# A change to a kernel

A Trainium2 kernel in raw Bass. Each change is traced through the code before it is run; then its result is given, and at the end why.

## The inputs

From the reference program:

~~~python
D_MODEL = 1024
BATCH = 1
SEQ = 512
DEPTH = 2
DEC_BATCH = 8
DEC_SEQ = 8
PAST_LEN = 2048
PAGE_SIZE = 128
N_EVEN = (DEPTH + 1) // 2
N_ODD = DEPTH // 2
ALPHA = (2 * DEPTH) ** 0.25
BETA = (8 * DEPTH) ** -0.25
LN_EPS = 1e-5
RMS_EPS = 1e-6
F32 = jnp.float32
A_WIDTH = D_MODEL // 2
POOL_WINDOWS = (2, 4, 8, 16)
A_GROUPS = len(POOL_WINDOWS)
A_GROUP_DIM = A_WIDTH // A_GROUPS
POOL_BUF = max(POOL_WINDOWS) - 1
B_WIDTH = D_MODEL // 2
B_HEADS = 4
B_HEAD_DIM = B_WIDTH // B_HEADS
CHUNK = 128
EVEN_IN = A_WIDTH + 2 * B_WIDTH
C_WIDTH = D_MODEL // 2
C_HEAD_DIM = 64
C_HEADS = C_WIDTH // C_HEAD_DIM
C_DECAY_LORA = 64
C_ICLR_LORA = 64
C_GATE_LORA = 128
C_COLS = 3 * C_WIDTH + C_DECAY_LORA + C_ICLR_LORA + C_GATE_LORA
RWKV_GN_EPS = 64e-5
D_HEADS = 8
D_NOPE = 64
D_ROPE = 32
D_VDIM = 64
Q_LORA = 256
KV_LORA = 128
D_WIDTH = D_HEADS * D_VDIM
D_COLS = Q_LORA + KV_LORA + D_ROPE
ODD_IN = C_COLS + D_COLS
MLA_SCALE = (D_NOPE + D_ROPE) ** -0.5
ROPE_BASE = 10000.0
~~~

The reference program's inputs, by name, type and shape:

~~~text
x_prompt: float32 [1, 512, 1024]
x_sample: float32 [8, 8, 1024]
state_pool_buf: float32 [1, 8, 15, 512]
state_rwkv: float32 [1, 8, 8, 64, 64]
state_shift: float32 [1, 8, 1, 1792]
cache_ckv: float32 [1, 160, 128, 128]
cache_kpe: float32 [1, 160, 128, 32]
page_table: int32 [8, 16]
ln_g: float32 [2, 2, 1024]
ln_b: float32 [2, 2, 1024]
w_in_even: float32 [1, 1024, 1536]
pool_w: float32 [1, 4, 128, 128]
pool_scale: float32 [1, 512]
sgu_ln_g: float32 [1, 512]
sgu_ln_b: float32 [1, 512]
sgu_w: float32 [1, 4, 128, 128]
sgu_b: float32 [1, 4, 128]
w_out_even: float32 [1, 1024, 1024]
w_in_odd: float32 [1, 1024, 2208]
rwkv_mu: float32 [1, 1792]
rwkv_w0: float32 [1, 512]
rwkv_w2: float32 [1, 64, 512]
rwkv_a0: float32 [1, 512]
rwkv_a2: float32 [1, 64, 512]
rwkv_g2: float32 [1, 128, 512]
rwkv_kk: float32 [1, 512]
rwkv_ka: float32 [1, 512]
rwkv_rk: float32 [1, 512]
rwkv_gn_g: float32 [1, 512]
rwkv_gn_b: float32 [1, 512]
mla_gq: float32 [1, 256]
mla_gkv: float32 [1, 128]
mla_wuq: float32 [1, 256, 768]
mla_wuk: float32 [1, 8, 128, 64]
mla_wuv: float32 [1, 8, 128, 64]
w_out_odd: float32 [1, 1024, 1024]
w_router: float32 [1024, 16]
router_bias: float32 [16]
w_gate: float32 [2, 16, 1024, 256]
w_up: float32 [2, 16, 1024, 256]
w_down: float32 [2, 16, 256, 1024]
~~~

## The kernel

This version passes the check below. Parts that the changes do not touch are left out, as marked.

~~~python
from contextlib import ExitStack
import numpy as np
import concourse.bass as bass
from concourse import mybir
ALU = mybir.AluOpType
ACT = mybir.ActivationFunctionType
AX = mybir.AxisListType
F32 = mybir.dt.float32
P = 128
D_MODEL = 1024
KC = D_MODEL // P
SEQ = 512
# ... lines 13 to 16 left out
NT = len(ROWS)
# ... lines 18 to 40 left out
DECAY = float(np.exp(-0.5))
# ... lines 42 to 47 left out
def constant_table():
# ... lines 49 to 97 left out
    put("iota", np.tile(np.arange(N_EXP) - float(N_EXP), (P, 1)))
# ... lines 99 to 113 left out
LAYERS = 2
# ... lines 115 to 127 left out
    before = lambda *names: [(name, t - 1, 0) for name in names] if t > 0 else []
    after = lambda *names: halves(t + 1, *names)
# ... lines 130 to 137 left out
    before = lambda *names: [(name, t - 1, 0) for name in names]
# ... lines 139 to 191 left out
for layer in range(LAYERS):
# ... lines 193 to 255 left out
for layer in range(LAYERS):
# ... lines 257 to 375 left out
def program(nc, A, outs):
    ctx = ExitStack()
    with ctx:
# ... lines 379 to 432 left out
        ln_affine = sem("ln_affine")
        ln_scaled = sem("ln_scaled")
# ... lines 435 to 452 left out
        scattered = [sem(f"scattered{k}") for k in range(LAYERS)]
# ... lines 454 to 458 left out
        gathered = [[sem(f"gathered{k}{i}") for i in range(NT)] for k in range(LAYERS)]
# ... lines 460 to 540 left out
            def step(ins):
                count[0] += 1
                ins.then_inc(s, 1)
                eng.wait_ge(s, count[0])
# ... lines 545 to 591 left out
        s1 = view(work, o, NT)
# ... lines 593 to 734 left out
        oS = small[:, 4 * NS + P:4 * NS + 2 * P]
        peak = view(stat, 350, 8)
        rsum = view(stat, 358, 4)
        rinv = view(stat, 362, 4)
        off = view(stat, 366, 1)
        max5 = view(stat, 368, 4, 5)
        sum5 = view(stat, 388, 5)
        rinvS = view(stat, 394, 1)
        peakS = view(stat, 396, 1)
        ofpair = lambda n: bank(n, 2, NH, DEC_T)
        table = ctx.enter_context(nc.sbuf_tensor("table", [1, DEC_B * NPG], mybir.dt.int32))
        by_batch = nc.dram_tensor("by_batch", [DEC_B, P, 2, KEYS_W], F32).ap()
        def tok(tile):
            return slice(P * tile, P * tile + ROWS[tile])
        def store(eng, dst, src):
            n_stores[0] += 1
            eng.dma_start(dst, src).then_inc(stored, 16)
        block = ctx.enter_context(nc.Block())
        @block.sync
        def _(sp):
            def load(n, last_job):
                if last_job is not None:
                    take(sp, last_job)
                if BLOCKS[n][0][0] != "scratch":
                    sp.dma_start(slot(n, SLOT), A["stream"][ROW_AT[n]]).then_inc(slot_loaded[n % NSLOT], 16)
            def load_spare(layer, j):
                sp.dma_start(sparse_slot(layer, j, SLOT), A["stream"][ROW_AT[FIRST_EXPERT_BLOCK[layer] + j]])\
                    .then_inc(spare_loaded[layer][j % NSPARSE], 16)
            def load_xT(tile):
                sp.dma_start(xT[:, :, tok(tile)], A["xT"][:, KC * P * tile:KC * P * tile + KC * ROWS[tile]]
                             .rearrange("p (c t) -> p c t", c=KC)).then_inc(xT_loaded[tile], 16)
            load_xT(0)
            n = 0
            while n < len(BLOCKS):
                key = BLOCKS[n][0]
                if n == 2:
                    for tile in range(1, NT):
                        load_xT(tile)
                if n == 3:
                    sp.dma_start(const[:, :], A["const"]).then_inc(const_loaded, 16)
                if n == 5:
                    sp.dma_start(x_t[:, :], A["x"]).then_inc(x_loaded, 16)
                if key == ("scratch", 0):
                    sp.wait_ge(table_loaded, 16)
                    for b in range(DEC_B):
                        for i in range(NPG):
                            page = sp.value_load(table[0:1, b * NPG + i:b * NPG + i + 1], min_val=0,
                                                 max_val=A["pages"].shape[0] - 1)
                            sp.dma_start(by_batch[b, :, :, P * i:P * i + P],
                                         A["pages"][bass.ds(page, 1), :, :].rearrange("o p (w n) -> (o p) w n", w=2))\
                                .then_inc(batch_gathered[b], 16)
                            g, at = i // 4, NPG * P + P * (i % 4)
                            sp.dma_start(by_batch[b, D_ROPE * g:D_ROPE * g + D_ROPE, 0, at:at + P],
                                         A["pages_kpe"][bass.ds(page, 1), :, :].rearrange("o r n -> (o r) n"))\
                                .then_inc(batch_gathered[b], 16)
                if key[0] in ("w_gu", "w_down") and n - NSLOT >= FIRST_EXPERT_BLOCK[key[1]]:
                    layer = key[1]
                    rest = range(n, FIRST_EXPERT_BLOCK[layer] + 3 * N_EXP)
                    take(sp, job(f"{layer}.p{NT - 1}"))
                    for j in (NSLOT, NSLOT + 1):
                        load_spare(layer, j)
                    flag = is_crowded(sp, layer)
                    with sp.If(flag > 0):
                        for m in rest:
                            load(m, BLOCKS[m - NSLOT][1])
                    with sp.Else():
                        sp.wait_ge(scattered[layer], 32 * NT)
                        for i in range(2):
                            sp.wait_ge(xg_loaded[layer][i], 16)
                        for j in range(NSLOT + 2, 3 * N_EXP):
                            if j >= NSPARSE:
                                take(sp, ejob(layer, (j - NSPARSE) // 3, "D1" if (j - NSPARSE) % 3 == 2 else "GU"))
                            load_spare(layer, j)
                        first = job(f"{layer}.e0")
                        used = len(SPARSE_ORDER)
                        landed(sp, first + used - NBANK, NBANK)
                        for b in range(NBANK):
                            skipped = sum(1 for m in range(first + used, first + DENSE - 2 * NT) if m % NBANK == b)
                            sp.sem_inc(filled[b], skipped)
                            sp.sem_inc(emptied[b], skipped)
# ... lines 815 to 820 stand in the diff
                n += 1
        @block.gpsimd
        def _(pool):
            def ln_params(k):
                pool.dma_start(lnp[:, :], A["ln"][k].partition_broadcast(P)).then_inc(ln_loaded, 16)
            def pool_mixture(layer):
                pool.wait_ge(rows_cleared, 16)
                pool.wait_ge(early_rows, layer + 1)
                for tile in range(NT):
                    if tile == BATCHES[1][0]:
                        pool.wait_ge(rows_ready, layer + 1)
                    r = ROWS[tile]
                    for k in range(2):
                        pool.indirect_dma_start(
                            out=xrows, out_offset=bass.IndirectOffsetOnAxis(ap=rowi[0:r, 2 * tile + k:2 * tile + k + 1], axis=0),
                            in_=x[0:r, tile, :], in_offset=None).then_inc(scattered[layer], 16)
                flag = is_crowded(pool, layer)
                with pool.If(flag > 0):
                    pool.nop()
                with pool.Else():
                    for e in range(LAST_E):
                        landed(pool, ejob(layer, e, "D0"), 2)
                        pool.dma_start(yrows[P * e:P * e + P, :], yS[:, e % NYS, :]).then_inc(y_stored[layer][e % NYS], 16)
                    for i in range(NYS):
                        pool.wait_ge(y_stored[layer][i], 16 * ((LAST_E - 1 - i) // NYS + 1))
                    pool.wait_ge(last_cleared, 16)
                    for tile in range(NT):
                        r = ROWS[tile]
                        for k in range(2):
                            pool.indirect_dma_start(
                                out=yg[tile][k][0:r], out_offset=None, in_=yrows,
                                in_offset=bass.IndirectOffsetOnAxis(ap=rowi[0:r, 2 * tile + k:2 * tile + k + 1], axis=0))\
                                .then_inc(gathered[layer][tile], 16)
            def recurrence():
                pool.wait_ge(scaled_ready, 2 * NT)
                for tile in range(NT):
                    r = ROWS[tile]
                    d = of_tile[tile % 2]
                    for half in range(2):
                        one = c("ident64", r).unsqueeze(1).broadcast_to([r, 4, HD])
                        landed(pool, rec("bA", tile, half), 1)
                        pool.tensor_tensor(d["XA"][0:r, half], one, d["Nd"][0:r, half], ALU.subtract).then_inc(x0_ready, 1)
                    take(pool, rec("kA", tile, 1))
                    for a in (beta, kappa):
                        if tile < SAMPLE:
                            at = a[:, :, tok(tile)].rearrange("p j (c t) -> p j c t", c=2)
                            by = dec[:, :, 2 * tile:2 * tile + 2].unsqueeze(3).broadcast_to([P, 4, 2, CH])
                        else:
                            at = a[:, :, tok(tile)].rearrange("p j (b t) -> p j b t", b=DEC_B)
                            by = decS.unsqueeze(3).broadcast_to([P, 4, DEC_B, DEC_T])
                        pool.tensor_tensor(at, at, by, ALU.mult).then_inc(decayed, 1)
                    if tile < SAMPLE:
                        if tile > 0:
                            landed(pool, rec("EQ", tile - 1, 0), 2)
                        one = c("ident64").unsqueeze(1).unsqueeze(1).broadcast_to([P, 4, 2, HD])
                        by = dec[:, :, 2 * tile:2 * tile + 2].unsqueeze(3).broadcast_to([P, 4, 2, HD])
                        pool.tensor_tensor(diag, one, by, ALU.mult).then_inc(diag_ready, 1)
                    else:
                        for name in ("M", "kA"):
                            landed(pool, rec(name, LAST, 0), 2)
                        for name in ("tokV", "tokA"):
                            landed(pool, rec(name, LAST), 1)
                        pool.dma_start(xs[:, ML_AT:ML_AT + 7, 0:512], A["mla"].rearrange("p (k n) -> p k n", k=7))\
                            .then_inc(mla_loaded, 16)
                        take(pool, rec("pT", tile))
                        by = decS.unsqueeze(3).broadcast_to([P, 4, DEC_B, HD])
                        pool.tensor_tensor(stateS, stateS, by, ALU.mult).then_inc(state_decayed, 1)
            def load_keys(b):
                pool.wait_ge(batch_gathered[b], 32 * NPG)
                if b >= NPGB:
                    take(pool, job(f"Sb{(b - NPGB) // 2}", 3))
                pool.dma_start(pages_at[b % NPGB][:, 0:KEYS_W], by_batch[b, :, 0, :]).then_inc(keys_loaded[b % NPGB], 16)
            def load_values(b):
                if b >= NPGB:
                    take(pool, job(f"Ob{(b - NPGB) // 2}"))
                pool.dma_start(pages_at[b % NPGB][:, KEYS_W:KEYS_W + NPG * P], by_batch[b, :, 1, 0:NPG * P])\
                    .then_inc(values_loaded[b % NPGB], 16)
            def place_queries(pair):
                if pair >= 2:
                    take(pool, job(f"S{4 * pair - 5}", 1))
# ... lines 901 to 1557 left out
                            for s, b in enumerate((2 * at, 2 * at + 1)):
                                i = pe.matmul(bank(n + g)[rows[s], :], qpeS[of, b].rearrange("p h t -> p (h t)"),
                                              kr[b % NPGB][of, :], start=False, stop=True, tile_position=(32 * g, HD * s))
                            done(i, n + g)
                elif name == "Tb":
                    before = job(f"Sb{at}")
                    landed(pe, before, 4)
                    for g in range(5):
                        claim(pe, n + g)
                        for k in range(4 if g < 4 else 0):
                            i = pe.transpose(bank(n + g, 4, P)[:, k, :], sS[:, g, P * k:P * k + P], ident)
                        if g == 4:
                            i = pe.transpose(bank(n + g)[0:NS, 0:P], sOwn, ident)
                        done(i, n + g)
                elif name == "Ob":
                    landed(pe, job(f"Tb{at}"), 5)
                    for b in (2 * at, 2 * at + 1):
                        pe.wait_ge(values_loaded[b % NPGB], 16 * (b // NPGB + 1))
                    claim(pe, n)
                    for k in range(NPG):
                        for s, b in enumerate((2 * at, 2 * at + 1)):
                            pe.matmul(bank(n)[rows[s], 0:P], pTs[:, k, rows[s]], kv[b % NPGB][:, k, :],
                                      start=(k == 0), stop=False)
                    for s in range(2):
                        i = pe.matmul(bank(n)[rows[s], 0:P], pTo[0:NS, rows[s]], ckv[0:NS, NT - 1, :], start=False, stop=True)
                    done(i, n)
                elif name == "oT":
                    landed(pe, job(f"Ob{at}"), 1)
                    claim(pe, n)
                    done(pe.transpose(bank(n)[:, 0:P], oS, ident), n)
                elif name == "1.o":
                    for u in range(N_UNIT if at == 0 else 0):
                        landed(pe, job(f"O{u}"), 1)
                    half_output(1, 0, at)
                elif name == "1.p":
                    half_output(1, 1, at)
                elif name == "ydS":
                    for k in range(DEC_B // 2):
                        landed(pe, job(f"oT{k}"), 1)
                    claim(pe, n)
                    for h in range(NH):
                        i = pe.matmul(bank(n)[rows[h % 2], NS * (h // 2):NS * (h // 2) + NS], wuv[:, HD * h:HD * h + HD],
                                      oTs[:, h].rearrange("p b t -> p (b t)"), start=True, stop=True)
                    done(i, n)
                else:
                    assert False, name
            if LAYERS > 1:
                odd()
                mixture(1)
        @block.scalar
        def _(act):
            step = stepper(act, act_step)
            def copy_xT(name, tile):
                for g in range(2):
                    n = job(name, g)
                    take(act, n)
                    give(act.copy(xT[:, 4 * g:4 * g + 4, tok(tile)], bank(n, 4, P)[:, :, 0:ROWS[tile]]), n)
            def norm(k, tile):
                i, r = NT * k + tile, ROWS[tile]
                act.wait_ge(ln_var, i + 1)
                act.activation(rstd[0:r, tile:tile + 1], rstd[0:r, tile:tile + 1], ACT.Sqrt).then_inc(ln_std, 1)
                act.wait_ge(ln_affine, i + 1)
                act.activation(x[0:r, tile, :], acc[0:r, tile, :], ACT.Identity, bias=nmr[0:r, tile:tile + 1],
                               scale=rstd[0:r, tile:tile + 1]).then_inc(ln_scaled, 1)
            def router_scores(layer, batch):
                a, b = BATCHES[batch]
                act.wait_ge(logits_ready, 2 * layer + batch + 1)
                act.activation(score[:, a:b, :], logit[:, a:b, :], ACT.Sigmoid).then_inc(scores_ready, 1)
            def mixture(layer):
                L = f"{layer}."
                for tile in range(NT):
                    if (layer, tile) != (1, 0):
                        norm(2 * layer, tile)
                    if tile == 3:
                        router_scores(layer, 0)
                    copy_xT(f"{L}mT{tile}", tile)
                router_scores(layer, 1)
                act.wait_ge(ln_done, (2 * layer + 1) * NT)
                for tile in range(NT):
                    r = ROWS[tile]
# ... lines 1638 to 1643 stand in the diff
                                n = job(f"{L}e{e}", 4 * m + 2 * s)
                                take(act, n)
                                give(act.activation(hg[:, e % 2, m, a:a + nn], bank(n)[:, 0:nn], ACT.Silu), n)
                with act.Else():
                    def load_rows(e):
                        act.dma_start(xg[:, e % NXG, :], xrows[P * e:P * e + P, :]).then_inc(xg_loaded[layer][e % NXG], 16)
                    def copy_output(e):
                        if e >= NYS:
                            act.wait_ge(y_stored[layer][e % NYS], 16 * (e // NYS))
                        for half in range(2 if e == LAST_E else 1):
                            n = ejob(layer, e, f"D{half}")
                            take(act, n)
                            give(act.copy(yS[:, e % NYS, 512 * half:512 * half + 512], bank(n)), n)
                    act.wait_ge(scattered[layer], 32 * NT)
                    for e in range(NXG):
                        load_rows(e)
                    for e in range(-1, N_EXP + 1):
                        if e + 1 < N_EXP:
                            n = ejob(layer, e + 1, "T0")
                            take(act, n)
                            give(act.copy(xgT[:, (e + 1) % 2, 0:4, :], bank(n, 4, P)), n)
                        if e == 1:
                            n = ejob(layer, LAST_E, "G0")
                            take(act, n)
                            give(act.copy(work[:, 4 * D_MODEL:4 * D_MODEL + 4 * P], bank(n)), n)
                        if e > 0:
                            n = ejob(layer, e - 1, "HT")
                            take(act, n)
                            give(act.copy(hTS[:, (e - 1) % 2, :, :], bank(n, 2, P)), n)
                        if e == LAST_E:
                            copy_output(e - 1)
                        if 0 <= e < N_EXP:
                            n = ejob(layer, e, "GU")
                            take(act, n)
                            if e > 0:
                                landed(act, ejob(layer, e - 1, "GU"), 1)
                            act.activation(hgS, bank(n)[:, 0:D_EXP], ACT.Silu).then_inc(silu_done[layer], 1)
                            if e + NXG < N_EXP:
                                take(act, ejob(layer, e, "T1"))
                                load_rows(e + NXG)
                        if e > 0 and e != LAST_E:
                            copy_output(e - 1)
            def gate(m):
                for s, (a, nn) in enumerate(HALVES):
                    n = au_job(m, s)
                    take(act, n)
                    give(act.activation(uT[:, m - 4, a:a + nn], bank(n)[:, 0:nn], ACT.Gelu), n)
            def pool_group(g):
                for s, (a, nn) in enumerate(SPLITS):
                    n = job(f"pool{g}", s)
                    take(act, n)
                    give(act.activation(cat[:, g, a:a + nn], bank(n)[:, 0:nn], ACT.Copy, scale=pscale[:, g:g + 1]), n)
            for tile in range(NT):
                n = job("v", tile)
                take(act, n)
                give(act.activation(vn[0:ROWS[tile], tile, :], bank(n)[0:ROWS[tile], :], ACT.Gelu), n)
            act.wait_ge(vn_var, 1)
            act.activation(vrstd, vrstd, ACT.Sqrt).then_inc(vn_std, 1)
            gate(4)
            act.wait_ge(even_loaded, 16)
            for g in range(HB - 1):
                gate(5 + g)
                pool_group(g)
            pool_group(HB - 1)
            mixture(0)
            def latent_rows(tile):
                r = ROWS[tile]
                n = job(f"dtok{tile}")
                take(act, n)
                give(act.copy(pd[0:r, tile, :], bank(n)[0:r, 0:D_COLS]), n)
            def odd():
                norm(1, 0)
                for tile in range(NT):
                    if tile + 1 < NT:
                        norm(1, tile + 1)
                    copy_xT(f"xT{tile}", tile)
                    if tile > 0:
                        latent_rows(tile - 1)
                latent_rows(NT - 1)
                for name, at in PREPARE:
# ... lines 1724 to 1892 left out
        def _(dve):
# ... lines 1894 to 1932 left out
                affine(k, tile)
            def first_of(out, key, top, a, b, width):
                nt = b - a
                step(dve.tensor_reduce(top, key, AX.X, ALU.max))
                step(dve.tensor_tensor(out, key, top.unsqueeze(2).broadcast_to([P, nt, width]), ALU.is_equal))
                iota = c("iota")[:, 0:width].unsqueeze(1).broadcast_to([P, nt, width])
                step(dve.tensor_tensor(out, out, iota, ALU.mult))
                step(dve.tensor_reduce(top, out, AX.X, ALU.min))
                step(dve.tensor_tensor(out, iota, top.unsqueeze(2).broadcast_to([P, nt, width]), ALU.is_equal))
            def copy_logits(layer, tile):
                r = ROWS[tile]
                n = job(f"{layer}.rt{tile}")
                take(dve, n)
                give(dve.tensor_copy(logit[0:r, tile, :], bank(n)[0:r, 0:N_EXP]), n)
                if tile + 1 in (b for _, b in BATCHES):
                    landed(dve, n, 1)
                    step(dve.memset(s2[:, 0:1], 0.0))
                    dve.memset(s2[:, 0:1], 0.0).then_inc(logits_ready, 1)
            def route(layer, batch):
                a, b = BATCHES[batch]
                nt = b - a
                of = lambda v: v[:, a:b]
                wide = lambda v: v.unsqueeze(3).broadcast_to([P, nt, NG, EPG])
                v4 = lambda v: v[:, a:b].rearrange("p t (g e) -> p t g e", g=NG)
                dve.wait_ge(scores_ready, 2 * layer + batch + 1)
                if batch == 0:
                    dve.wait_ge(router_loaded, 32)
                step(dve.tensor_tensor(of(biased), of(score), rbias.unsqueeze(1).broadcast_to([P, nt, N_EXP]), ALU.add))
                pair = of(biased).rearrange("p t (q e) -> p t q e", e=2)
                hi = of(t0)[:, :, 0:2 * NG]
                both_of = of(t1)[:, :, 0:2 * NG]
                dve.tensor_tensor(hi, pair[:, :, :, 0], pair[:, :, :, 1], ALU.max)
                step(dve.tensor_tensor(both_of, pair[:, :, :, 0], pair[:, :, :, 1], ALU.add))
                hi2 = hi.rearrange("p t (g q) -> p t g q", q=2)
                sum2 = both_of.rearrange("p t (g q) -> p t g q", q=2)
                dve.tensor_tensor(of(gs), hi2[:, :, :, 0], hi2[:, :, :, 1], ALU.add)
                step(dve.tensor_tensor(of(gt), sum2[:, :, :, 0], sum2[:, :, :, 1], ALU.max))
                step(dve.tensor_tensor(of(gs), of(gs), of(gt), ALU.max))
                first_of(of(gm), of(gs), s1[:, a:b], a, b, NG)
                step(dve.tensor_scalar(of(gt), of(gm), 2 * BIG, -BIG, ALU.mult, ALU.add))
                step(dve.tensor_tensor(v4(t0), v4(biased), wide(of(gt)), ALU.min))
                first_of(of(sel), of(t0), s1[:, a:b], a, b, N_EXP)
                step(dve.scalar_tensor_tensor(of(t0), of(sel), -2 * BIG, of(t0), ALU.mult, ALU.add))
                first_of(of(t1), of(t0), s1[:, a:b], a, b, N_EXP)
                dve.tensor_tensor(of(both), of(sel), of(t1), ALU.add).then_inc(sel_ready, 1)
                dve.wait_ge(sel_ready, 2 * layer + batch + 1)
                if batch == 0:
                    dve.tensor_copy(earlier[:, 1, :], both[:, 0, :])
                    dve.tensor_tensor(earlier[:, 2, :], both[:, 0, :], both[:, 1, :], ALU.add).then_inc(counted, 1)
                else:
                    dve.tensor_tensor(earlier[:, 1, :], earlier[:, 0, :], both[:, 3, :], ALU.add)
                    dve.tensor_tensor(earlier[NS:P, 2, :], earlier[NS:P, 0, :], both[NS:P, 3, :], ALU.add)
                    step(dve.tensor_tensor(earlier[0:NS, 2, :], earlier[0:NS, 0, :], both[0:NS, 3, :], ALU.add))
                    dve.tensor_tensor(earlier[0:NS, 2, :], earlier[0:NS, 2, :], both[0:NS, 4, :], ALU.add).then_inc(counted, 1)
                step(dve.tensor_tensor(of(gates), of(both), of(score), ALU.mult))
                step(dve.tensor_reduce(s2[:, a:b], of(gates), AX.X, ALU.add))
                step(dve.reciprocal(s2[:, a:b], s2[:, a:b]))
                step(dve.tensor_tensor(of(gates), of(gates), s2[:, a:b].unsqueeze(2).broadcast_to([P, nt, N_EXP]), ALU.mult))
            def assign(layer, batch):
                a, b = BATCHES[batch]
                nt = b - a
                of = lambda v: v[:, a:b]
                n = job(f"{layer}.pos{batch}")
                take(dve, n)
                pos = bank(n, 3, N_EXP)
                base = c("rowbase")
                if batch == 0:
                    give(dve.tensor_tensor(of(t0), pos, base.unsqueeze(1).broadcast_to([P, nt, N_EXP]), ALU.add), n)
                else:
                    dve.tensor_tensor(t0[:, 3], pos[:, 0], base, ALU.add)
                    dve.tensor_tensor(t0[0:NS, 4], pos[0:NS, 1], base[0:NS], ALU.add)
                    give(dve.tensor_reduce(s1[:, 0:1], pos[:, 2], AX.X, ALU.max), n)
                landed(dve, n, 1)
                for k, one in enumerate((sel, t1)):
                    dve.tensor_tensor(of(biased), of(one), of(t0), ALU.mult)
                    step(dve.tensor_tensor(of(one), of(one), of(gates), ALU.mult))
                    dve.tensor_reduce(row[:, a:b, k], of(biased), AX.X, ALU.add)
                    step(dve.tensor_reduce(gate2[:, a:b, k], of(one), AX.X, ALU.add))
                i = dve.tensor_copy(rowi[:, 2 * a:2 * b], row[:, a:b].rearrange("p t k -> p (t k)"))
                if batch == 0:
# ... lines 2013 to 2019 stand in the diff
                dve.memset(nobody, 0.0)
                dve.memset(earlier[:, 0, :], 0.0)
                step(dve.memset(logit[:, NT - 1, :], 0.0))
                norm_output(layer, 0)
                norm_output(layer, 1)
                copy_logits(layer, 0)
                norm_output(layer, 2)
                copy_logits(layer, 1)
                norm_output(layer, 3)
                copy_logits(layer, 2)
                route(layer, 0)
                norm_output(layer, 4)
                copy_logits(layer, 3)
                assign(layer, 0)
                copy_logits(layer, 4)
                route(layer, 1)
                assign(layer, 1)
                dve.wait_ge(acc_scaled, NT * (layer + 1))
                flag = is_crowded(dve, layer)
                steps_before = step.count[0]
                with dve.If(flag > 0):
                    for e in range(N_EXP):
                        for m in range(2):
                            for s, (a, nn) in enumerate(SPLITS):
                                n = job(f"{L}e{e}", 4 * m + 2 * s)
                                landed(dve, n, 1)
                                take(dve, n + 1)
                                give(dve.tensor_tensor(hT[:, e % 2, m, a:a + nn], hg[:, e % 2, m, a:a + nn],
                                                       bank(n + 1)[:, 0:nn], ALU.mult), n + 1)
                        for half in range(2):
                            for tile in range(NT):
                                r = ROWS[tile]
                                n = job(f"{L}e{e}", 8 + NT * half + tile)
                                take(dve, n)
                                cols = slice(512 * half, 512 * half + 512)
                                give(dve.scalar_tensor_tensor(acc[0:r, tile, cols], bank(n)[0:r, :], gates[0:r, tile, e:e + 1],
                                                              acc[0:r, tile, cols], ALU.mult, ALU.add), n)
                    landed_all(dve, f"{L}e{N_EXP - 1}")
                    for tile in range(NT):
                        row_stats(2 * layer + 1, tile)
                        scale_rows(2 * layer + 1, tile)
                        affine(2 * layer + 1, tile)
                steps_after = step.count[0]
                step.count[0] = steps_before
                with dve.Else():
                    def copy_output(e):
                        n = ejob(layer, e, "D1")
                        if e >= NYS:
                            dve.wait_ge(y_stored[layer][e % NYS], 16 * (e // NYS))
                        take(dve, n)
                        give(dve.tensor_copy(yS[:, e % NYS, 512:], bank(n)), n)
                    for tile in range(NT):
                        r = ROWS[tile]
                        i = dve.tensor_scalar(gate_at[tile][0:r], c("lastslots", r), t0[0:r, tile, LAST_E:], gates[0:r, tile, LAST_E:],
                                              ALU.is_equal, ALU.mult)
                    i.then_inc(last_gates, 1)
                    for e in range(-1, N_EXP):
                        if e + 1 < N_EXP:
                            n = ejob(layer, e + 1, "T1")
                            take(dve, n)
                            give(dve.tensor_copy(xgT[:, (e + 1) % 2, 4:8, :], bank(n, 4, P)), n)
                        if e == 1:
                            n = ejob(layer, LAST_E, "G1")
                            take(dve, n)
                            give(dve.tensor_copy(gate_by[NT - 1], bank(n)[:, 0:NS]), n)
                        if e == LAST_E:
                            copy_output(e - 1)
                        if e >= 0:
                            n = ejob(layer, e, "GU")
                            dve.wait_ge(silu_done[layer], e + 1)
                            give(dve.tensor_tensor(hS[:, e % 2, :], hgS, bank(n)[:, D_EXP:], ALU.mult), n)
                        if 0 < e < LAST_E:
                            copy_output(e - 1)
                    def add_row(tile, k):
                        r = ROWS[tile]
                        if k == 0:
                            dve.wait_ge(gathered[layer][tile], 32)
                        dve.scalar_tensor_tensor(acc[0:r, tile, :], yg[tile][k][0:r], gate2[0:r, tile, k:k + 1],
                                                 acc[0:r, tile, :], ALU.mult, ALU.add).then_inc(combined[layer], 1)
                        dve.wait_ge(combined[layer], 2 * tile + k + 1)
# ... lines 2100 to 2552 left out
~~~

## The check

Each version is built for the chip and then run in the instruction-level simulator with its race detector on. The run must end, and the outputs must be finite and agree with the reference within bounds. A version can fail by a data race, a semaphore race, a deadlock, NaN or inf, wrong values, a read of memory that it has not written, or a refusal by the build. The simulator fills memory that was never written with NaN and refuses most reads of bytes that still belong to an earlier tile. The race detector takes semaphore waits and drains, with what follows from them, as order. Queue order serves between TensorE's matmuls and transposes, except in the row-tile case below; on another engine it does not order a compute instruction's write after an earlier compute instruction's read, whatever the distance. It also counts as data races, when nothing orders them, two engines on one PSUM bank and 32-partition quadrant, reads included; two matmuls from different row tiles of one tiling mode into one bank and quadrant; and two Pool instructions in which different Q7 cores both read or both write the same 16 partitions, the cores being counted from each operand's start partition. A wait on an engine's compute instruction covers its earlier compute instructions. Most reads of SBUF or PSUM bytes last written under another tensor's name are refused, padding included.

## Change 1, to the kernel above

~~~diff
--- before.py
+++ after.py
@@ -815,6 +815,8 @@
                         at = FIRST_EXPERT_BLOCK[layer]
                         for i in range(NSLOT):
                             sp.sem_inc(slot_loaded[i], 16 * sum(1 for j in range(NSLOT, 3 * N_EXP) if (at + j) % NSLOT == i))
+                        for tile in range(NT):
+                            sp.wait_ge(gathered[layer][tile], 32)
                     n = rest.stop
                     continue
                 load(n, BLOCKS[n - NSLOT][1] if n >= NSLOT else None)
@@ -1638,6 +1640,7 @@
                     act.activation(acc[0:r, tile, :], x[0:r, tile, :], ACT.Copy, scale=ALPHA).then_inc(acc_scaled, 1)
                 flag = is_crowded(act, layer)
                 with act.If(flag > 0):
+                    act.wait_ge(scattered[layer], 32 * NT)
                     for e in range(N_EXP):
                         for m in range(2):
                             for s, (a, nn) in enumerate(SPLITS):
@@ -2013,7 +2016,7 @@
                     i.then_inc(early_rows, 1)
                     step(dve.tensor_tensor(earlier[:, 0, :], earlier[:, 2, :], both[:, 2, :], ALU.add))
                 else:
-                    step(dve.tensor_scalar(s1[:, 0:1], s1[:, 0:1], float(P), None, ALU.is_gt))
+                    step(dve.tensor_scalar(s1[:, 0:1], s1[:, 0:1], 10.0, None, ALU.is_gt))
                     dve.tensor_copy(crowded[0:1, 0:1], s1[0:1, 0:1]).then_inc(rows_ready, 1)
             def mixture(layer):
                 L = f"{layer}."
~~~

### Trace

1. Hunk 1: at the end of the SP `Else()` arm, five waits `gathered[layer][tile]` at 32. Hunk 2: at the head of ACT's `If(flag > 0)` arm, a wait `scattered[layer]` at `32 * NT`. Hunk 3: the crowding threshold on `s1[:, 0:1]` goes from `float(P)` = 128 to 10.0. It feeds `crowded[0:1, 0:1]`. No buffer, bank or shape is added.

2. Hunk 3, operand and value. `tensor_scalar(s1, s1, 10.0, None, ALU.is_gt)` keeps its form with an fp32 immediate, which the Trainium skill describes for VectorE scalars. `s1[:, 0:1]` holds the maximum over `pos[:, 2]`. The printed comparison with P reads as rows per expert. With SEQ 512 and 8 × 8 decode rows there are 576 rows, each choosing two experts, so 1152 assignments. Any N_EXP below 116 leaves some expert with more than 10. The exact N_EXP is left out; at 16 experts the mean would be 72. `is_crowded` therefore very probably answers 1 on every engine, in both layers.

3. Consequence: the dense arms execute. SP loads `rest`, Pool does `nop`, ACT and DVE run their expert loops. The passing version need not have exercised these arms, so its success says little about them.

4. Hunk 2: can the wait be met? Pool issues two scatters for each of five tiles, 16 each: 10 × 16 = 160 = 32 × 5, before Pool's flag. They need `early_rows` at layer + 1 and `rows_ready`, both raised by DVE before its `is_crowded`. ACT waits after the same flag. No cycle arises, and the semaphore is per layer, so layer 1 starts from zero. The full count also means all data landed, as the Trainium skill requires of a DMA semaphore.

5. What does that wait protect? Scatters read `x[0:r, tile, :]`. After layer 0, ACT's `norm(1, tile)` rewrites `x`. The wait precedes that on ACT in program order, which closes this write after read. DVE's later `affine` waits behind ACT's scaling by the names shown; its body is left out.

6. Hunk 1: each tile gets two gathers, 2 × 16 = 32, so the value is reachable. The gathers need stored outputs of all experts but the last, whose weights SP has already issued. No cycle; with the dense arm taken, these waits do not run.

7. Dense buffers: does `hg[:, e % 2]` get rewritten too soon at e = 2? ACT takes a GU job of e = 2, which PE issues after the down jobs of e = 0, and those need `hT` from DVE's multiply. Ordered, if the omitted PE arm takes the jobs in number order. `acc`: job 8 of e = 0 and of e = 1 are 18 jobs apart; a claim of the later bank needs the release of an earlier DVE job, so the read of `acc` follows the completed write. Closed for NBANK at most 8.

8. Before the flag SP executes `for j in (NSLOT, NSLOT + 1): load_spare(layer, j)`. These DMAs write `sparse_slot(layer, j, SLOT)` and raise `spare_loaded[layer][j % NSPARSE]`. Does any dense line wait for them? SP's `If` arm calls only `load(m, ...)`, using `slot_loaded`. ACT's and DVE's dense arms contain no `spare_loaded` wait, and Pool's is a `nop`. The dense PE arm is left out.

9. With the dense arm, two weight transfers may thus remain unobserved. A DMA's completion is not always implied by a later one on the same queue, by the Trainium skill. In layer 1 the same expression issues spares again, and between the layers the spare region may serve odd-layer data; the address mapping is left out. If the regions coincide and the dense PE code lacks a wait, that is an unordered write against a write or read. The sparse arm would have consumed these slots with a wait; the dense arm discards them.

10. Step accounting: `step.count[0] = steps_before` resets for the second arm; the balancing lines after it are left out, so no claim is made on them.

11. Weighing: arithmetic in the dense arm uses the normalised `gates` and agrees in form with the two-expert sum. The new waits are satisfiable. The fault with most support is the discarded spare loads, which no printed dense line awaits; its certainty depends on the omitted PE arm and mapping. The forecast is a data race in the dense path, with a pass as the serious alternative.

Verdict before the run: it fails with a data race (chance of passing: 45 in 100).

### Result

The version passed the check.

## Why change 1 passed

A near version failed with a data race:

~~~text
RaceCondition: Single-core race (core 0)
WRITE(x) without proper synchronization with prior op READ(x) that updates scattered0 to 32, but this WRITE only waited on scattered0 >= 0. The prior op is SDMA packets on SWDGE queue 0 (qPoolDynamic) engines 0,1,2,3,4,5,6,7,8,9,10,11,12,13,14,15 (#12 on engine 0).
Prior Instruction I-3017 :  PL DMACopy out=[dt.float32@xrows_set:[[1024, 2560], [1, 1024]]] in=[dt.float32@x_set:[[5120, 128], [1, 1024]], dt.int32@rowi_set+1:[[10, 128], [1, 1]], R[Pool_last_index_3015]] queue=qPoolDynamic mode=Copy oob_is_err=True cce_op=AluOpType.bypass single_packet=False ant_dge_precooked=False  update:S[scattered0]+=16
[cut]
~~~

From that version to this one:

~~~diff
--- before.py
+++ after.py
@@ -816,4 +816,6 @@
                         for i in range(NSLOT):
                             sp.sem_inc(slot_loaded[i], 16 * sum(1 for j in range(NSLOT, 3 * N_EXP) if (at + j) % NSLOT == i))
+                        for tile in range(NT):
+                            sp.wait_ge(gathered[layer][tile], 32)
                     n = rest.stop
                     continue
@@ -1639,4 +1641,5 @@
                 flag = is_crowded(act, layer)
                 with act.If(flag > 0):
+                    act.wait_ge(scattered[layer], 32 * NT)
                     for e in range(N_EXP):
                         for m in range(2):
~~~

Lowering the threshold to 10.0 most likely sends both layers into the dense arms. There the riskiest place is `x`. Pool's scatters read `x[0:r, tile, :]` by DMA, and later `norm` writes `x` again on ACT.

In the printed sparse arm, ACT runs `act.wait_ge(scattered[layer], 32 * NT)`. The dense arm had no such wait on ACT, DVE or SP, and Pool's is a `nop`. The change puts the same wait at the head of ACT's `If`. Ten scatters of 16 give 160 = 32 × 5, so it can be met, and Pool issues them all before its own flag.

The near version lacks that wait. Its message names I-3017, a scatter reading `x` from tile 0 (`rowi_set+1`, so k = 1) that takes `scattered0` to 32. It is set against a write that waited only for `scattered0 >= 0`. The message does not print the write; likely it is `norm(1, ...)` after layer 0. Its value 0 fits the dense arm.

The rule is the message's, and the skill agrees: a DMA's data is known to be done only at the full semaphore count. Before the change, the sparse arm's own wait gave the protection, if that arm was the one taken. The five `gathered` waits sit in SP's `Else` and do not bear on this message.

On a chip. No chip run of this version is shown, and a pass in the simulator leaves that open.

The trace in hindsight. Step 8 reads the printed lines correctly. Steps 9 and 11 went wrong. From `load_spare(layer, j)` for `(NSLOT, NSLOT + 1)` they made a fault out of a wait that no printed dense line has, without a second access to race with. No printed dense line is shown to read or overwrite those bytes, since the address mapping is left out. The printed code offers only an open question there, while a data race needs a named pair. Step 11 nevertheless ranked it above a pass. The passing version still contains those two loads, and the detector reported nothing on them. Which omitted line, if any, orders them is not shown.

Step 5 had the deciding place right: scatter reads of `x`, the later `norm` write, and the new wait between them. Step 4's count of 160 is right too. Step 5 leaned partly on `affine` for DVE, whose body is not printed; the ACT part suffices for ACT's writes. Steps 2 and 7 recount correctly (1152 assignments, 18 jobs).

To carry over. When a change switches a kernel to a branch it rarely takes, check that, on the path through the new arm, each asynchronous read begun before the branch is known complete, as by a full completion wait, before the buffer is rewritten. Such a missing wait is a data race only once the second access to those bytes is found.
